# A change to a kernel

A Trainium2 kernel in raw Bass. Each change is traced through the code before it is run; then its result is given, and at the end why.

## The inputs

From the reference program:

~~~python
D_MODEL = 1024
BATCH = 1
SEQ = 256
DEPTH = 1
DEC_BATCH = 8
DEC_SEQ = 4
PAST_LEN = 256
PAGE_SIZE = 128
HEAD_DIM = 64
N_HEADS_MOBA = D_MODEL // (2 * HEAD_DIM)
N_HEADS_WIN = D_MODEL // (2 * HEAD_DIM)
MOBA_BLOCK = 256
MOBA_TOPK = 3
Q_CHUNK = 128
WIN_PATTERNS = ((128, 1), (512, 4), (2048, 16))
WIN_MAX = 2048
BAND_Q = 128
N_EXPERTS = 32
TOP_K = 4
D_EXPERT = D_MODEL
SWIGLU_LIMIT = 7.0
SWIGLU_ALPHA = 1.702
LN_EPS = 1e-5
RMS_EPS = 1e-6
ATTN_SCALE = HEAD_DIM ** -0.5
DN_ALPHA = (2 * DEPTH) ** 0.25
DN_BETA = (8 * DEPTH) ** -0.25
kernel_name = 'hybrid_moba_longnet_moe_step'
~~~

The reference program's inputs, by name, type and shape:

~~~text
x_prompt: float32 [1, 256, 1024]
x_sample: float32 [8, 4, 1024]
cache_k_moba: float32 [1, 20, 128, 8, 64]
cache_v_moba: float32 [1, 20, 128, 8, 64]
state_k_win: float32 [1, 8, 256, 8, 64]
state_v_win: float32 [1, 8, 256, 8, 64]
page_table: int32 [8, 2]
w_in: float32 [1, 1024, 3072]
gn_moba: float32 [1, 512]
gn_win: float32 [1, 512]
w_out: float32 [1, 1024, 1024]
ln1_g: float32 [1, 1024]
ln1_b: float32 [1, 1024]
w_router: float32 [1, 1024, 32]
b_router: float32 [1, 32]
w_gate_up: float32 [1, 32, 1024, 2048]
b_gate_up: float32 [1, 32, 2048]
w_down: float32 [1, 32, 1024, 1024]
b_down: float32 [1, 32, 1024]
ln2_g: float32 [1, 1024]
ln2_b: float32 [1, 1024]
~~~

## The kernel

This version passes the check below. Parts that the changes do not touch are left out, as marked.

~~~python
from contextlib import ExitStack
import numpy as np
import concourse.bass as bass
from concourse import mybir
F32 = mybir.dt.float32
I32 = mybir.dt.int32
U32 = mybir.dt.uint32
ALU = mybir.AluOpType
ACT = mybir.ActivationFunctionType
AXX = mybir.AxisListType.X
D = 1024
KC = D // 128
SEQ = 256
DB, DS = 8, 4
NS = DB * DS
T = SEQ + NS
TILES = ((0, 128), (128, 128), (256, NS))
H, HD = 8, 64
G = 512
PAST = 256
PAGE = 128
E, TOPK = 32, 4
PAIRS = E // 2
SLOTS = 64
CHUNKS = -(-T // SLOTS)
PATTERNS = ((128, 1), (512, 4), (2048, 16))
ALPHA = 2.0 ** 0.25
SCALE = HD ** -0.5
LN_EPS, RMS_EPS = 1e-5, 1e-6
LIMIT, SWISH = 7.0, 1.702
NEG = -1e30
UNITS = 12
RING = 8
VRING, KRING = 6, 4
ORDER = (2, 0, 1)
SLOPES = [2.0 ** (-8.0 * (h + 1) / H) for h in range(H)]
C_ID, C_TRI, C_ONE, C_IOTA = 0, 128, 256, 384
C_SEL = C_IOTA + CHUNKS * SLOTS
C_HEAD = C_SEL + 2 * SLOTS
C_END = C_HEAD + H
A_DIST, A_MASK, A_SAMP = 0, 384, 384 * 3
SW = PAST + NS
A_END = A_SAMP + 4 * SW
def multiplicity(d):
    return sum((d % dil == 0) & (d <= win) for win, dil in PATTERNS)
def seen(d, group):
    n = (d >= 0) * (multiplicity(d) if group else 1)
    return np.where(n > 0, np.log(np.maximum(n, 1)), NEG).astype(np.float32)
def constant_tables():
    keep = np.zeros((128, C_END), np.float32)
    p = np.arange(128)
    keep[:, C_ID:C_ID + 128] = np.eye(128)
    keep[:, C_TRI:C_TRI + 128] = p[:, None] < p[None, :]
    keep[:, C_ONE:C_ONE + 128] = 1
    keep[:, C_IOTA:C_SEL] = np.arange(CHUNKS * SLOTS)
    for n in range(4):
        for e in range(2):
            keep[32 * n + e, C_SEL + e * SLOTS:C_SEL + (e + 1) * SLOTS] = 1
    keep[p, C_HEAD + p // DS % H] = 1
    att = np.zeros((128, A_END), np.float32)
    d = np.concatenate([128 + p[:, None] - np.arange(256), p[:, None] - np.arange(128)], 1)
# ... lines 62 to 65 left out
    for g in range(2):
        for quad in range(2):
# ... lines 68 to 74 left out
            att[:, at:at + SW] = np.maximum(s, NEG)
    return keep, att
class Count:
    def __init__(self, sem):
        self.sem, self.n = sem, 0
    def on(self, ins, by=1):
        ins.then_inc(self.sem, by)
        self.n += by
        return self.n
def build_layer(nc, x_prompt, x_sample, cache_k, cache_v, state_k, state_v, page_table, w_in, gn_moba,
# ... lines 85 to 90 left out
    def place(name, shape, at=None, dt=F32):
        size = 4 * int(np.prod(shape[1:]))
        if at is None:
            at = cursor[0]
            cursor[0] += size + (-size) % 32
        assert at + size <= nc.sbuf_usable_end, (name, at + size - nc.sbuf_usable_end)
        return nc.alloc_sbuf_tensor_at(name, shape, dt, offset=at)
    keep = place("keep", [128, C_END])
    ident, tri, ones = keep[:, C_ID:C_ID + 128], keep[:, C_TRI:C_TRI + 128], keep[:, C_ONE:C_ONE + 128]
    hx = place("hx", [128, 3, D])
    acc_at = cursor[0]
# ... lines 102 to 156 left out
    wblk = place("wblk", [128, 4, KC, 256])
    wout = place("wout", [128, KC, D], at=w_at)
    kT = place("kT", [128, 4, 4, PAST])
    x_at = max(cursor[0] - 4 * KC * T, ring_at + 8 * 16384)
    xT = place("xT", [128, KC, T], at=x_at)
    bank = [nc.alloc_psum_tensor(f"bank{i}", [128, 512], F32) for i in range(8)]
    names = """consts_in x_in pages_in w_in_landed0 w_in_landed1 w_in_landed2 w_in_landed3 wout_in k_landed0 k_landed1
# ... lines 164 to 167 left out
        samp_turned samp_copied samp_mixed samp_taken qblk_ready rms_squared rms_summed rms_rooted outs_normed
        outs_turned outT_ready outT_scaled attended hx_varied hx_scaled hx_rooted upper_ready hx_centred
        hx_ready hx_turned hxT_ready logitsT_done logitsT_ready routed logits_used expo_ready masks_ready
        weights_ready counted comb_turned combT_ready spread_down route_ready unit0 unit1 unit2 unit3 unit4
# ... lines 172 to 175 left out
    sems = {n: nc.alloc_semaphore(n) for n in names}
    S = type("Semaphores", (), sems)
# ... lines 178 to 190 left out
    def columns(n):
        col[0] += n
        assert col[0] <= 512
        return col[0] - n
# ... lines 195 to 201 left out
    def s_(c, n=1, rows=slice(0, 128)):
        return small[rows, c:c + n]
    def spread_over(ap, n):
        return ap.unsqueeze(2).broadcast_to([ap.shape[0], ap.shape[1], n])
# ... lines 206 to 212 left out
    for g, kind, _ in kv_jobs:
        last = copied_at[12 * g + 4 * kind + 7]
        kv_slot.append(max(last, (kv_slot or [0])[-1] + 1))
    def rows_turned(n):
        kind = kv_jobs[n][1]
        return (S.kstage_ready, S.vtok_ready)[kind], sum(k2 == kind for _, k2, _ in kv_jobs[:n + 1])
    STEP0 = 14
    KEYS0 = 24 - STEP0
    STEPS = KEYS0 + 2 * 4 + 3
    assert STEPS >= 2 * H + 3
    def proj_bank(n):
        return 2 + n % 4 if n < 12 else 4 + n % 2
    def keys_at(step):
        m = 2 * (step - KEYS0)
        return (m, m + 1) if 0 <= m < 16 else ()
    def quad_at(step, lag):
        q, r = divmod(step - lag - KEYS0, 2)
        return q if r == 0 and 0 <= q < 4 else None
    def pair_of(p):
        return slice(2 * p, 2 * p + 2) if isinstance(p, int) else bass.ds(p * 2, 2)
    assert 2 * UNITS % RING == 0
    ROUNDS = 2 * UNITS // RING
    def slot_of(odd, u):
        return (UNITS * odd + u - 1) % RING
    def unit_value(m, odd, u):
        return m * (16 * ROUNDS) + 16 * ((UNITS * odd + u - 1) // RING + 1)
    LOGIT_BANK = (7, 2, 7)
    def stored_after(n):
        return 16 * sum(DB if (g, t) == (1, 2) else 1 for g in range(2) for t in range(3) if 3 * g + t < n)
    COPIES = 16 * (2 * DB + 5 + DB)
    block = ctx.enter_context(nc.Block())
    def skip(eng, sem, i, n, first=0):
        eng.wait_ge(sem, i * n + first)
        eng.sem_inc(sem, n)
# ... lines 247 to 264 left out
    def _(sp):
# ... lines 266 to 268 left out
        def load_w_in(n):
            if n >= 4:
                sp.wait_ge(S.projected, 2 * (n - 3))
            c = 256 * block_order[n]
            sp.dma_start(wblk[:, n % 4], w_in_v[:, :, c:c + 256]).then_inc(w_landed[n % 4], 16)
        for n in range(4):
            load_w_in(n)
        def load_keys(m, ap_of, ring_of, sem):
            g, quad, b4 = key_jobs[m]
            b = 4 * quad + b4
            if g == 0:
                for c in range(2):
                    sp.dma_start(ring_of[:, c, :], ap_of[0][bass.ds(page[2 * b + c], 1), :, :].rearrange(
                        "a p n -> p (a n)")).then_inc(sem, 16)
            else:
                for c in range(2):
                    sp.dma_start(ring_of[:, c, :], ap_of[1][b, :, c, :]).then_inc(sem, 16)
        def load_k(m):
            if m >= KRING:
                sp.wait_ge(S.keys_turned, 2 * (m - KRING + 1))
            load_keys(m, (pages_k, win_k), kring[:, m % KRING], k_landed[m % KRING])
        def load_v(m):
            if m >= VRING:
                sp.wait_ge(S.samp_mixed, (m - VRING) // 4 + 1)
            load_keys(m, (pages_v, win_v), vring[:, m % VRING], v_landed[m % VRING])
# ... lines 294 to 301 left out
        def load_unit(p, odd, u, to=None, sem=None):
            slot = slot_of(odd, u)
            dst = (ring[slot] if to is None else to)[:, :].rearrange("p (e n) -> p e n", e=2)
            if u < 8:
                src = w_gate_up[0, pair_of(p), 128 * u:128 * u + 128, :].rearrange("e p n -> p e n")
            else:
                v = 256 * (u - 8)
                src = w_down[0, pair_of(p), v:v + 256, :].rearrange("e (p c) n -> p e (c n)", c=2)
            sp.dma_start(dst, src).then_inc(unit_in[slot] if sem is None else sem, 16)
        def load_bias(p):
            src = b_gate_up[0, pair_of(p), :].rearrange("e (n c) -> e n c", c=512)
            for n in range(4):
                sp.dma_start(bias_rows[32 * n:32 * n + 2, :], src[:, n, :]).then_inc(S.bias_in, 16)
        load_bias(0)
        k_next, v_next = KRING, VRING
        for ks, vs, quarter in ((4, 0, 0), (2, 0, 1), (2, 4, 2), (4, 4, 3), (0, 2, None)):
# ... lines 318 to 323 left out
            if quarter is not None:
                sp.wait_ge(S.projected, 24)
                c = slice(2 * quarter, 2 * quarter + 2)
                sp.dma_start(wout[:, c, :], w_out_v[:, c, :]).then_inc(S.wout_in, 16)
        sp.wait_ge(S.samp_summed, 4)
        sp.wait_ge(S.head_summed, 16)
# ... lines 330 to 349 left out
        def unit_free(m, odd, u):
            before = UNITS * odd + u - RING
            if before < 0:
                m, before = m - 1, before + 2 * UNITS
            i, u = m * 2 + before // UNITS, before % UNITS
            if u == 7:
                sp.wait_ge(S.gate_up_done, i * 4 + 4)
            elif u == 11:
                sp.wait_ge(S.down_done, i + 1)
            else:
                sp.wait_ge(S.unit_used, i * (UNITS - 2) + (u + 1 if u < 7 else u))
        def load_units(m, odd, us):
            for u in us:
                unit_free(m, odd, u)
                load_unit(m * 2 + odd, odd, u)
        def next_bias(i):
            sp.wait_ge(S.bias_used, i + 1)
            load_bias(i + 1)
# ... lines 368 to 375 left out
        def more(i, p, c, m, odd):
            sp.wait_ge(S.bias_used, i)
            load_bias(p)
            for u in range(UNITS):
                unit_free(m, odd, u)
                load_unit(p, odd, u)
        def none(i, m, odd):
            sp.wait_ge(S.bias_used, i)
            sp.sem_inc(S.bias_in, 64)
            for u in range(UNITS):
                unit_free(m, odd, u)
                sp.sem_inc(unit_in[slot_of(odd, u)], 16)
# ... lines 388 to 396 left out
    def _(pool):
        n_k = n_v = 0
        state_rows = iter([(b, *sd) for b in range(DB) for sd in ((state_k, k_win_s), (state_v, v_win_s))])
        def copy_state(n):
            for _ in range(n):
                b, src, dst = next(state_rows)
                pool.dma_start(dst[0, b, 0:PAST].rearrange("s h d -> s (h d)"),
                               src[0, b].rearrange("s h d -> s (h d)")).then_inc(S.copies_out, 16)
        def block_queries(g):
            pool.wait_ge(S.proj_copied, copied_at[12 * g + 3])
            for j in range(4):
                for half in range(2):
                    r = slice(64 * half, 64 * half + 64)
                    nc.gpsimd.tensor_copy(
                        qblk[r, g, :, j, 8 * j + 4 * half:8 * j + 4 * half + 4],
                        qkvT[r, 12 * g + j, SEQ:T].rearrange("p (b q) -> p b q", b=DB)).then_inc(S.qblk_ready, 1)
# ... lines 413 to 440 left out
        def add_bias(x, t, gained, done, nth):
            n = TILES[t][1]
            for half in range(2):
                c = slice(512 * half, 512 * half + 512)
                pool.wait_ge(gained, 2 * nth + half + 1)
                nc.gpsimd.tensor_tensor(x[0:n, t, c], x[0:n, t, c], ln_b[0:n, c], ALU.add).then_inc(done, 1)
        pool.wait_ge(S.ln1_in, 32)
        for nth, t in enumerate(ORDER):
            add_bias(hx, t, S.hx_gained, S.hx_ready, nth)
        pool.wait_ge(S.ln2_in, 32)
        for nth, t in enumerate(ORDER):
            add_bias(acc, t, S.y_gained, S.y_normed, nth)
    @block.tensor
    def _(pe):
        def turn(out, in_):
            return nc.tensor.transpose(out, in_, ident[0:in_.shape[0], 0:in_.shape[0]])
        pe.wait_ge(S.consts_in, 16)
        pe.wait_ge(S.x_in, 48)
        for k in range(KC):
            if k >= 2:
                pe.wait_ge(S.xT_ready, k - 1)
            for t, (t0, n) in enumerate(TILES):
                ins = turn(bank[k % 2][:, t0:t0 + n], hx[0:n, t, 128 * k:128 * k + 128])
            ins.then_inc(S.x_turned, 1)
        pe.wait_ge(S.xT_ready, KC)
        def turn_kv(n):
            g, kind, t = kv_jobs[n]
            t0, rows = TILES[t]
            ft = 12 * g + 4 + 4 * kind
            pe.wait_ge(S.proj_copied, copied_at[ft + 3])
            if n >= 2:
                pe.wait_ge(*rows_turned(n - 2))
            elif n == 1:
                pe.wait_ge(S.gn_ready, 1)
            for j in range(4):
                ins = turn(bank[6 + n % 2][0:rows, 128 * j:128 * j + 128], qkvT[:, ft + j, t0:t0 + rows])
            ins.then_inc(S.kv_turned, 1)
        def project(n):
            blk = n // 2
            if n % 2 == 0:
                pe.wait_ge(w_landed[blk % 4], 16 * (blk // 4 + 1))
            banks = 4 if n < 12 else 2
            if n >= 4:
                pe.wait_ge(S.proj_copied, n - banks + 1)
            for k in range(KC):
                ins = nc.tensor.matmul(bank[proj_bank(n)][:, 0:T],
                                       wblk[:, blk % 4, k, 128 * (n % 2):128 * (n % 2) + 128], xT[:, k, :],
                                       start=(k == 0), stop=(k == KC - 1))
            ins.then_inc(S.projected, 1)
        def head_scores(n):
            g, h = divmod(n, H)
            r = slice(64 * (h % 2), 64 * (h % 2) + 64)
            pe.wait_ge(S.proj_copied, copied_at[12 * g + 4 + h // 2])
            q, k = qkvT[r, 12 * g + h // 2, :], qkvT[r, 12 * g + 4 + h // 2, :]
            if n >= 2:
                pe.wait_ge(S.head_summed, n - 1)
            nc.tensor.matmul(bank[n % 2][:, 0:256], q[:, 128:256], k[:, 0:256], start=True, stop=True)
            nc.tensor.matmul(bank[n % 2][:, 256:384], q[:, 0:128], k[:, 0:128],
                             start=True, stop=True).then_inc(S.head_scored, 1)
        def head_turn(n):
            pe.wait_ge(S.head_exped, 2 * n + 2)
            if n:
                pe.wait_ge(S.probs_copied, n)
            for c in range(3):
                ins = turn(bank[2][:, 128 * c:128 * c + 128], headP[:, n % 2, 128 * c:128 * c + 128])
            ins.then_inc(S.probs_turned, 1)
        def head_mix(n):
            g, h = divmod(n, H)
            pe.wait_ge(S.probs_copied, n + 1)
            pe.wait_ge(S.vtok_ready, 3 * g + 2)
            if n:
                pe.wait_ge(S.head_taken, n)
            P, out = headPT[:, n % 2, :], bank[3]
            v = [vtok[:, t, g, 64 * h:64 * h + 64] for t in range(2)]
            nc.tensor.matmul(out[:, 0:64], P[:, 256:384], v[0], start=True, stop=True)
            nc.tensor.matmul(out[:, 64:128], P[:, 0:128], v[0], start=True, stop=False)
            nc.tensor.matmul(out[:, 64:128], P[:, 128:256], v[1], start=False, stop=True).then_inc(S.head_mixed, 1)
        def turn_keys(m):
            pe.wait_ge(k_landed[m % KRING], 32 * (m // KRING + 1))
            for c in range(2):
                if m:
                    pe.wait_ge((S.keys_copied_act, S.keys_copied_dve)[c], m)
                else:
                    pe.wait_ge(S.proj_copied, 24)
                for j in range(4):
                    ins = turn(bank[4 + c][:, 128 * j:128 * j + 128], kring[:, m % KRING, c, 128 * j:128 * j + 128])
                ins.then_inc(S.keys_turned, 1)
        def samp_scores(q):
            g, quad = divmod(q, 2)
            if q:
                pe.wait_ge(S.samp_summed, q)
            else:
                pe.wait_ge(S.kstage_ready, 6)
                pe.wait_ge(S.vtok_ready, 6)
                pe.wait_ge(S.qblk_ready, 16)
            pe.wait_ge(S.keys_copied_act, 4 * q + 4)
            pe.wait_ge(S.keys_copied_dve, 4 * q + 4)
            for part in range(2):
                for j in range(4):
                    for b4 in range(4):
                        out = bank[6][32 * b4:32 * b4 + 32, 0:PAST] if part == 0 else bank[6][32 * b4:32 * b4 + 32, PAST:SW]
                        k = kT[:, b4, j, :] if part == 0 else qkvT[:, 12 * g + 4 + j, SEQ:T]
                        ins = nc.tensor.matmul(out, qblk[:, g, 4 * quad + b4, j, :], k, start=(j == 0), stop=(j == 3),
                                               tile_position=(0, 32 * b4))
            ins.then_inc(S.samp_scored, 1)
        def samp_turn(q):
            pe.wait_ge(S.samp_scaled, q + 1)
            if q:
                pe.wait_ge(S.samp_taken, q)
            turn(bank[7][:, 0:128], sampP[:, 0:128])
            turn(bank[7][:, 128:256], sampP[:, 128:256])
            turn(bank[7][0:NS, 256:384], sampP[:, 256:SW]).then_inc(S.samp_turned, 1)
        def samp_mix(q):
            g = q // 2
            pe.wait_ge(S.samp_copied, 2 * q + 2)
            for b4 in range(4):
                m = 4 * q + b4
                pe.wait_ge(v_landed[m % VRING], 32 * (m // VRING + 1))
            for c in range(3):
                for b4 in range(4):
                    p = slice(32 * b4, 32 * b4 + 32)
                    lhs = sampPT[:, c, p] if c < 2 else sampPT[0:NS, 2, p]
                    rhs = vring[:, (4 * q + b4) % VRING, c, :] if c < 2 else vtok[0:NS, 2, g, :]
                    ins = nc.tensor.matmul(bank[7][p, :], lhs, rhs, start=(c == 0), stop=(c == 2),
                                           tile_position=(0, 32 * b4))
            ins.then_inc(S.samp_mixed, 1)
        for slot in range(STEP0 + STEPS):
            if slot < 24:
                project(slot)
            if slot == 1:
                pe.wait_ge(S.gn_in, 32)
                turn(bank[7][:, 0:KC], gn_rows[:, :]).then_inc(S.gn_turned, 1)
            if slot in kv_slot:
                turn_kv(kv_slot.index(slot))
            s = slot - STEP0
            keys = keys_at(s)
            if 0 <= s < 2 * H:
                head_scores(s)
            if quad_at(s, 2) is not None:
                samp_scores(quad_at(s, 2))
            if keys:
                turn_keys(keys[0])
            if 1 <= s <= 2 * H:
                head_turn(s - 1)
            if keys:
                turn_keys(keys[1])
            if 2 <= s <= 2 * H + 1:
                head_mix(s - 2)
            if quad_at(s, 4) is not None:
                samp_mix(quad_at(s, 4))
            if quad_at(s, 3) is not None:
                samp_turn(quad_at(s, 3))
        pe.wait_ge(S.outs_normed, 1)
        for k in range(KC):
            if k >= 2:
                pe.wait_ge(S.outT_ready, k - 1)
            turn(bank[k % 2][:, 0:128], otok[:, 0, 128 * k:128 * k + 128])
            turn(bank[k % 2][:, 128:256], otok[:, 1, 128 * k:128 * k + 128]).then_inc(S.outs_turned, 1)
        pe.wait_ge(S.outs_normed, 2)
        for q in range(4):
            turn(bank[2 + q][0:64, 0:128], otS[:, q, :]).then_inc(S.outs_turned, 1)
        pe.wait_ge(S.wout_in, 64)
        def out_product(t, between=()):
            t0, rows = TILES[t]
            order = [(k, half) for half in range(2) for k in range(KC)] if t == 1 else \
                    [(k, half) for k in range(KC) for half in range(2)]
            for n, (k, half) in enumerate(order):
                out = bank[6 + half][NS * half:NS * half + NS, :] if t == 2 else bank[2 + 2 * t + half]
                ins = nc.tensor.matmul(out[:, :], xT[:, k, t0:t0 + rows], wout[:, k, 512 * half:512 * half + 512],
                                       start=(k == 0), stop=(k == KC - 1))
                if n == 15 or (t, n) == (1, 7):
                    ins.then_inc(S.attended, 1)
                if between and n in (10, 12, 14):
                    between[(n - 10) // 2]()
        def turn_hx(nth):
            t = ORDER[nth]
            rows = TILES[t][1]
            for a in range(2):
                pe.wait_ge(S.hx_ready, 2 * nth + a + 1)
                if nth:
                    pe.wait_ge(S.hxT_ready, 2 * nth)
                for k in range(4 * a, 4 * a + 4):
                    ins = turn(bank[a][:, 128 * (k % 4):128 * (k % 4) + rows], hx[0:rows, t, 128 * k:128 * k + 128])
                ins.then_inc(S.hx_turned, 1)
        def logits_product(nth):
            t0, rows = TILES[ORDER[nth]]
            if nth == 0:
                pe.wait_ge(S.router_in, 32)
                pe.wait_ge(S.upper_ready, 1)
            for k in range(KC):
                if k % 4 == 0:
                    pe.wait_ge(S.hxT_ready, 2 * nth + k // 4 + 1)
                ins = nc.tensor.matmul(bank[6][0:E, t0:t0 + rows], wrt[:, k, :], xT[:, k, t0:t0 + rows],
                                       start=(k == 0), stop=(k == KC - 1))
            ins.then_inc(S.logitsT_done, 1)
        def turn_logits(nth):
            t = ORDER[nth]
            t0, rows = TILES[t]
            pe.wait_ge(S.logitsT_ready, nth + 1)
            turn(bank[LOGIT_BANK[nth]][0:rows, E * t:E * t + E], lgT[:, t0:t0 + rows]).then_inc(S.routed, 1)
        def stages(nth):
            return [lambda f=f: f(nth) for f in (turn_hx, logits_product, turn_logits)]
        pe.wait_ge(S.outT_scaled, 1)
        out_product(2)
        pe.wait_ge(S.outT_ready, KC)
        out_product(0, stages(0))
        out_product(1, stages(1))
        for stage in stages(2):
            stage()
        pe.wait_ge(S.masks_ready, 3)
        for t, (t0, rows) in enumerate(TILES):
            for s in range(t + 1):
                r = TILES[s][1]
                lhs = (tri if s == t else ones)[0:r, 0:rows]
                nc.tensor.matmul(bank[3][0:rows, E * t:E * t + E], lhs, mask3[0:r, s, :], start=(s == 0), stop=(s == t))
        for s in range(3):
            r = TILES[s][1]
            ins = nc.tensor.matmul(bank[3][0:32, 3 * E:4 * E], ones[0:r, 0:32], mask3[0:r, s, :], start=(s == 0), stop=(s == 2))
        ins.then_inc(S.counted, 1)
        def turn_comb():
            pe.wait_ge(S.weights_ready, 3)
            for t, (t0, rows) in enumerate(TILES):
                ins = turn(bank[4][0:E, t0:t0 + rows], comb[0:rows, t, :])
            ins.then_inc(S.comb_turned, 1)
        def add_biases():
            pe.wait_ge(S.combT_ready, 1)
            pe.wait_ge(S.bdn_in, 16)
            for j in range(6):
                t, half = divmod(j, 2)
                t0, rows = TILES[t]
                if j >= 2:
                    pe.wait_ge(S.added, j - 1)
                nc.tensor.matmul(bank[4 + half][0:rows, :], combT[:, t0:t0 + rows],
                                 bdn[:, 512 * half:512 * half + 512], start=True, stop=True).then_inc(S.spread_down, 1)
        def gather(i, turned_before):
            pe.wait_ge(S.picked, i * 2 + 1)
            if turned_before is not None:
                pe.wait_ge(S.actT_ready, turned_before)
            for a in range(2):
                for k in range(4 * a, 4 * a + 4):
                    for t, (t0, rows) in enumerate(TILES):
                        ins = nc.tensor.matmul(bank[6 + a][:, 128 * (k % 4):128 * (k % 4) + 128],
                                               hx[0:rows, t, 128 * k:128 * k + 128], pick[0:rows, t, :],
                                               start=(t == 0), stop=(t == 2))
                ins.then_inc(S.gathered, 1)
        def gate_up(i, m, odd, between={}):
            pe.wait_ge(S.xg_ready, i * 2 + 2)
            pe.wait_ge(S.act_ready, i * 4)
            pe.wait_ge(S.bias_in, i * 64 + 64)
            for n in range(4):
                r = slice(32 * n, 32 * n + 2)
                for e in range(2):
                    ins = nc.tensor.matmul(bank[n][64 * e:64 * e + 64, :],
                                           keep[r, C_SEL + SLOTS * e:C_SEL + SLOTS * (e + 1)],
                                           bias_rows[r, :], start=True, stop=False, tile_position=(32 * n, 64 * e))
            ins.then_inc(S.bias_used, 1)
            for k in range(KC):
                w = ring[slot_of(odd, k)]
                if isinstance(i, int) and i == 0 and k == 0:
                    w = first
                    pe.wait_ge(S.first_in, 16)
                else:
                    pe.wait_ge(unit_in[slot_of(odd, k)], unit_value(m, odd, k))
                for n in range(4):
                    for e in range(2):
                        ins = nc.tensor.matmul(bank[n][64 * e:64 * e + 64, :], xg[:, k, 64 * e:64 * e + 64],
                                               w[:, 2048 * e + 512 * n:2048 * e + 512 * n + 512],
                                               start=False, stop=(k == KC - 1))
                    if k == KC - 1:
                        ins.then_inc(S.gate_up_done, 1)
                if k < KC - 1:
                    ins.then_inc(S.unit_used, 1)
                if k in between:
                    between[k]()
        def turn_weights(i, copied_before):
            pe.wait_ge(S.picked, i * 2 + 2)
            pe.wait_ge(S.xg_ready, copied_before)
            for t, (t0, rows) in enumerate(TILES):
                ins = turn(bank[6][:, t0:t0 + rows], pickw[0:rows, t, :])
            ins.then_inc(S.pickw_turned, 1)
        def turn_act(i, copied_before):
            for a in range(2):
                pe.wait_ge(S.act_ready, i * 4 + (2 * a + 2))
                if a == 0:
                    pe.wait_ge(S.xg_ready, copied_before)
                else:
                    pe.wait_ge(S.spread_ready, i + 1)
                for j in range(4 * a, 4 * a + 4):
                    f = 256 * (j // 2)
                    ins = turn(bank[7 - a][:, 128 * (j % 4):128 * (j % 4) + 128], up[:, f + j % 2:f + 256:2])
                ins.then_inc(S.act_turned, 1)
        def down(i, m, odd):
            pe.wait_ge(S.added, i * 6 + 6)
            for v in range(4):
                u = 8 + v
                w = ring[slot_of(odd, u)]
                pe.wait_ge(unit_in[slot_of(odd, u)], unit_value(m, odd, u))
                pe.wait_ge(S.actT_ready, i * 2 + (1 if v < 2 else 2))
                for c in range(2):
                    j = 2 * v + c
                    for half in range(2):
                        for e in range(2):
                            at = 2048 * e + 1024 * c + 512 * half
                            ins = nc.tensor.matmul(bank[4 + half][64 * e:64 * e + 64, :], actT[:, j, 64 * e:64 * e + 64],
                                                   w[:, at:at + 512], start=(j == 0), stop=(j == KC - 1))
                if v < 3:
                    ins.then_inc(S.unit_used, 1)
            ins.then_inc(S.down_done, 1)
        def combine(i):
            pe.wait_ge(S.y_ready, i * 2 + 2)
            pe.wait_ge(S.spread_ready, i + 1)
            for j in range(6):
                t, half = divmod(j, 2)
                t0, rows = TILES[t]
                if j >= 2:
                    pe.wait_ge(S.added, i * 6 + (6 + j - 1))
                nc.tensor.matmul(bank[4 + half][0:rows, :], spread[:, t0:t0 + rows], ybuf[:, 512 * half:512 * half + 512],
                                 start=True, stop=True).then_inc(S.mixed, 1)
        def finish(i, m, odd, m_next):
            gather(i + 1, i * 2)
            turn_weights(i, i * 2 + 3)
            turn_act(i, i * 2 + 4)
            down(i, m, odd)
            gate_up(i + 1, m_next, 1 - odd, {3: lambda: combine(i)})
        gather(0, None)
        pe.wait_ge(S.route_ready, 1)
        gate_up(0, 0, 0, {1: turn_comb, 3: add_biases})
        with pe.Fori(0, PAIRS // 2 - 1) as m:
            finish(m * 2, m, 0, m)
            finish(m * 2 + 1, m, 1, m + 1)
        last = PAIRS - 1
        finish(last - 1, last // 2, 0, last // 2)
        turn_weights(last, 2 * last + 1)
        turn_act(last, 2 * last + 2)
        down(last, last // 2, 1)
        combine(last)
        def more(i, p, c, m, odd):
            gather(i, i * 2)
            gate_up(i, m, odd)
            turn_weights(i, i * 2 + 1)
            turn_act(i, i * 2 + 2)
            down(i, m, odd)
            combine(i)
        def none(i, m, odd):
            for sem, n in ((S.gathered, 2), (S.bias_used, 1), (S.unit_used, UNITS - 2), (S.gate_up_done, 4),
                           (S.pickw_turned, 1), (S.act_turned, 2), (S.down_done, 1), (S.mixed, 6)):
                skip(pe, sem, i, n)
        further_passes(pe, more, none)
    @block.scalar
    def _(act):
        act.dma_start(keep[:, :], keep_table).then_inc(S.consts_in, 16)
        act.dma_start(page_sb[:, :], page_table.rearrange("b j -> (b j)").unsqueeze(0)).then_inc(S.pages_in, 16)
        act.dma_start(gn_rows[0:4, :], gn_moba.rearrange("a (k p) -> (a k) p", p=128)).then_inc(S.gn_in, 16)
        act.dma_start(gn_rows[4:8, :], gn_win.rearrange("a (k p) -> (a k) p", p=128)).then_inc(S.gn_in, 16)
        def copy(out, in_, **kw):
            return nc.scalar.activation(out, in_, ACT.Copy, **kw)
        def k_rows(n):
            g, kind, t = kv_jobs[n]
            rows = TILES[t][1]
            done = 3 * g + t
            act.wait_ge(S.kv_turned, n + 1)
            if done:
                act.wait_ge(S.kstage_stored, stored_after(done))
            copy(kstage[0:rows, :], bank[6 + n % 2][0:rows, :]).then_inc(S.kstage_ready, 1)
        def copy_keys(m):
            act.wait_ge(S.keys_turned, 2 * m + 1)
            if m >= 4:
                act.wait_ge(S.samp_scored, m // 4)
            copy(kT[:, m % 4, :, 0:128], bank[4][:, :].rearrange("p (j c) -> p j c", j=4)).then_inc(S.keys_copied_act, 1)
        for slot in range(STEP0 + STEPS):
            if slot < 24:
                act.wait_ge(S.projected, slot + 1)
                copy(qkvT[:, tile_order[slot], :], bank[proj_bank(slot)][:, 0:T]).then_inc(S.proj_copied, 1)
            if slot == 3:
                act.dma_start(att[:, :], att_table).then_inc(S.att_in, 16)
            if slot == 5:
                act.dma_start(ln_g[:, :], ln1_g[0:1, :].broadcast_to([128, D])).then_inc(S.ln1_in, 16)
                act.dma_start(ln_b[:, :], ln1_b[0:1, :].broadcast_to([128, D])).then_inc(S.ln1_in, 16)
            if slot in kv_slot and kv_jobs[kv_slot.index(slot)][1] == 0:
                k_rows(kv_slot.index(slot))
            s = slot - STEP0
            keys = keys_at(s)
            if keys:
                copy_keys(keys[0])
            if 0 <= s < 2 * H:
                act.wait_ge(S.head_maxed, 2 * s + 2)
                if s >= 2:
                    act.wait_ge(S.probs_turned, s - 1)
                for t, cols in ((0, slice(256, 384)), (1, slice(0, 256))):
                    nc.scalar.activation(headP[:, s % 2, cols], headS[:, s % 2, cols], ACT.Exp, bias=s_(c_max + 2 * s + t),
                                         accum_out=s_(c_sum + 2 * s + t)).then_inc(S.head_exped, 1)
            if keys:
                copy_keys(keys[1])
            if 1 <= s <= 2 * H:
                m = s - 1
                act.wait_ge(S.probs_turned, m + 1)
                if m >= 2:
                    act.wait_ge(S.head_mixed, m - 1)
                copy(headPT[:, m % 2, :], bank[2][:, 0:384]).then_inc(S.probs_copied, 1)
            if 3 <= s <= 2 * H + 2:
                m = s - 3
                act.wait_ge(S.head_taken, m + 1)
                for t in range(2):
                    if m or t:
                        act.wait_ge(S.rms_squared, 2 * m + t)
                    nc.scalar.activation(s_(c_junk, 64), otok[:, t, 64 * m:64 * m + 64], ACT.Square,
                                         accum_out=s_(c_ssq + 16 * t + m)).then_inc(S.rms_squared, 1)
            q = quad_at(s, 3)
            if q is not None:
                act.wait_ge(S.samp_turned, q + 1)
                if q:
                    act.wait_ge(S.samp_mixed, q)
                copy(sampPT[:, 0:2, :], bank[7][:, 0:256].rearrange("p (c q) -> p c q", c=2)).then_inc(S.samp_copied, 1)
                copy(sampPT[0:NS, 2, :], bank[7][0:NS, 256:384]).then_inc(S.samp_copied, 1)
            q = quad_at(s, 2)
            if q is not None:
                act.wait_ge(S.samp_maxed, q + 1)
                if q:
                    act.wait_ge(S.samp_turned, q)
                nc.scalar.activation(sampP[:, :], sampS[:, :], ACT.Exp, bias=s_(c_smax + q),
# ... lines 861 to 868 left out
        def root(t, varied, rooted, nth):
            mv = s_(c_mv + 4 * t, 4, slice(0, TILES[t][1]))
            act.wait_ge(varied, nth + 1)
            nc.scalar.activation(mv[:, 1:2], mv[:, 1:2], ACT.Sqrt).then_inc(rooted, 1)
        def normalise(x, t, scaled, centred, nth):
            n = TILES[t][1]
            mv = s_(c_mv + 4 * t, 4, slice(0, n))
            act.wait_ge(scaled, nth + 1)
            for half in range(2):
                c = slice(512 * half, 512 * half + 512)
                nc.scalar.activation(x[0:n, t, c], x[0:n, t, c], ACT.Identity, bias=mv[:, 2:3],
                                     scale=mv[:, 1:2]).then_inc(centred, 1)
        def copy_logits(nth):
            t0, rows = TILES[ORDER[nth]]
            for a in range(2):
                act.wait_ge(S.hx_turned, 2 * nth + a + 1)
                copy(xT[:, 4 * a:4 * a + 4, t0:t0 + rows],
                     bank[a][:, :].rearrange("p (k c) -> p k c", k=4)[:, :, 0:rows]).then_inc(S.hxT_ready, 1)
            act.wait_ge(S.logitsT_done, nth + 1)
            copy(lgT[:, t0:t0 + rows], bank[6][0:E, t0:t0 + rows]).then_inc(S.logitsT_ready, 1)
        act.wait_ge(S.attended, 1)
        copy(upper[:, :], bank[7][NS:2 * NS, :]).then_inc(S.upper_ready, 1)
        for nth, t in enumerate(ORDER):
            root(t, S.hx_varied, S.hx_rooted, nth)
            normalise(hx, t, S.hx_scaled, S.hx_centred, nth)
            copy_logits(nth)
        act.wait_ge(S.logits_used, 3)
        nc.scalar.activation(s_(c_exp, 12), s_(c_diff, 12), ACT.Exp).then_inc(S.expo_ready, 1)
        def take_gathered(i):
            for a in range(2):
                act.wait_ge(S.gathered, i * 2 + (a + 1))
                copy(xg[:, 4 * a:4 * a + 4, :], bank[6 + a][:, :].rearrange("p (k s) -> p k s", k=4)).then_inc(S.xg_ready, 1)
        def sigmoids(i):
            for n in range(4):
                c = slice(256 * n, 256 * n + 256)
                act.wait_ge(S.clipped, i * 4 + (n + 1))
                nc.scalar.activation(sig[:, c], gate[:, c], ACT.Sigmoid, scale=SWISH).then_inc(S.sigmoided, 1)
        def take_turned(i):
            act.wait_ge(S.pickw_turned, i + 1)
            copy(spread[:, :], bank[6][:, 0:T]).then_inc(S.spread_ready, 1)
            for a in range(2):
                act.wait_ge(S.act_turned, i * 2 + (a + 1))
                copy(actT[:, 4 * a:4 * a + 4, :], bank[7 - a][:, :].rearrange("p (k s) -> p k s", k=4)).then_inc(
                    S.actT_ready, 1)
        def take_down(i):
            act.wait_ge(S.down_done, i + 1)
            for half in range(2):
                copy(ybuf[:, 512 * half:512 * half + 512], bank[4 + half][:, :]).then_inc(S.y_ready, 1)
# ... lines 917 to 927 left out
        def more(i, p, c, m, odd):
            take_gathered(i)
            sigmoids(i)
            take_turned(i)
            take_down(i)
        def none(i, m, odd):
            for sem, n in ((S.xg_ready, 2), (S.sigmoided, 4), (S.spread_ready, 1), (S.actT_ready, 2), (S.y_ready, 2)):
                skip(act, sem, i, n)
# ... lines 936 to 943 left out
    def _(dve):
        step = Count(S.dve_done)
        def link(ins):
            dve.wait_ge(step.sem, step.on(ins))
        V = nc.vector
# ... lines 949 to 956 left out
        def v_rows(n):
            g, kind, t = kv_jobs[n]
            rows = TILES[t][1]
            dve.wait_ge(S.kv_turned, n + 1)
            V.tensor_copy(vtok[0:rows, t, g, :], bank[6 + n % 2][0:rows, :]).then_inc(S.vtok_ready, 1)
        def head_front(n):
# ... lines 963 to 972 left out
            for t, cols in ((0, slice(256, 384)), (1, slice(0, 256))):
                V.tensor_reduce(s_(c_max + 2 * n + t), headS[:, s, cols], AXX, ALU.max, negate=True).then_inc(S.head_maxed, 1)
        def head_back(n):
            s = n % 2
            dve.wait_ge(S.head_exped, 2 * n + 2)
            link(V.reciprocal(s_(c_rec + 2 * n, 2), s_(c_sum + 2 * n, 2)))
            dve.wait_ge(S.head_mixed, n + 1)
            link(V.tensor_scalar(otok[:, 0, 64 * n:64 * n + 64], bank[3][:, 0:64], s_(c_rec + 2 * n), None, ALU.mult))
            V.tensor_scalar(otok[:, 1, 64 * n:64 * n + 64], bank[3][:, 64:128], s_(c_rec + 2 * n + 1), None,
                            ALU.mult).then_inc(S.head_taken, 1)
        def rms(a, o, nth, sem):
            link(V.tensor_scalar(a, a, 1.0 / HD, RMS_EPS, ALU.mult, ALU.add))
            dve.sem_inc(S.rms_summed, 1)
            dve.wait_ge(S.rms_rooted, nth)
            link(V.reciprocal(a, a))
            V.tensor_tensor(o, o, spread_over(a, HD), ALU.mult).then_inc(sem, 1)
        def rms_of_prompt():
            dve.wait_ge(S.rms_squared, 32)
            rms(s_(c_ssq, 32), otok[:, :, :].rearrange("p t (h d) -> p (t h) d", h=2 * H), 1, S.outs_normed)
        heads = keep[:, C_HEAD:C_HEAD + H]
        def copy_keys(m):
            dve.wait_ge(S.keys_turned, 2 * m + 2)
            if m >= 4:
                dve.wait_ge(S.samp_scored, m // 4)
            V.tensor_copy(kT[:, m % 4, :, 128:256], bank[5][:, :].rearrange(
                "p (j c) -> p j c", j=4)).then_inc(S.keys_copied_dve, 1)
        for slot in range(STEP0 + STEPS):
# ... lines 1000 to 1017 left out
            if q is not None:
# ... lines 1019 to 1023 left out
                dve.wait_ge(S.samp_summed, q + 1)
                V.tensor_reduce(s_(c_smax + q), sampS[:, :], AXX, ALU.max, negate=True).then_inc(S.samp_maxed, 1)
            if s == 2 * H + 3:
                rms_of_prompt()
# ... lines 1028 to 1049 left out
        def variance(t, varied):
            n = TILES[t][1]
            mv = s_(c_mv + 4 * t, 4, slice(0, n))
            link(V.bn_aggr(mv[:, 0:2], s_(c_stat + 12 * t, 12, slice(0, n)).rearrange("p (a c) -> p a c", a=2)))
            V.tensor_scalar(mv[:, 1:2], mv[:, 1:2], LN_EPS, None, ALU.add).then_inc(varied, 1)
        def scales(t, nth, rooted, scaled):
            mv = s_(c_mv + 4 * t, 4, slice(0, TILES[t][1]))
            dve.wait_ge(rooted, nth + 1)
            link(V.reciprocal(mv[:, 1:2], mv[:, 1:2]))
            V.scalar_tensor_tensor(mv[:, 2:3], mv[:, 0:1], -1.0, mv[:, 1:2], ALU.mult, ALU.mult).then_inc(scaled, 1)
        def gain(x, t, nth, centred, gained):
            n = TILES[t][1]
            for half in range(2):
                c = slice(512 * half, 512 * half + 512)
                dve.wait_ge(centred, 2 * nth + half + 1)
                V.tensor_tensor(x[0:n, t, c], x[0:n, t, c], ln_g[0:n, c], ALU.mult).then_inc(gained, 1)
        def attended(nth):
# ... lines 1067 to 1070 left out
            for half in range(2):
# ... lines 1072 to 1075 left out
                link(V.bn_stats(s_(c_stat + 12 * t + 6 * half, 6, slice(0, n)), hx[0:n, t, c]))
            variance(t, S.hx_varied)
            scales(t, nth, S.hx_rooted, S.hx_scaled)
            gain(hx, t, nth, S.hx_centred, S.hx_gained)
# ... lines 1080 to 1085 left out
        def choose(nth):
# ... lines 1087 to 1094 left out
            link(V.tensor_copy(idx[:, t, :], idx_u[:, t, :]))
            link(V.tensor_tensor(chosen[:, t], keep[:, C_IOTA:C_IOTA + E].unsqueeze(1).broadcast_to([128, TOPK, E]),
                                 spread_over(idx[:, t, 0:TOPK], E), ALU.is_equal))
            V.tensor_reduce(mask3[:, t, :], chosen[:, t].rearrange("p k e -> p e k"), AXX, ALU.add).then_inc(S.masks_ready, 1)
            dve.wait_ge(S.masks_ready, nth + 1)
            link(V.tensor_scalar(posm[0:n, t, :], mask3[0:n, t, :], -4096.0, 4096.0, ALU.mult, ALU.add))
        def slot_numbers():
            dve.wait_ge(S.counted, 1)
            places = bank[3][:, 0:2 * E].rearrange("p (t e) -> p t e", t=2)
            step.on(V.tensor_tensor(posm[:, 0:2, :], posm[:, 0:2, :], places, ALU.add))
            step.on(V.tensor_tensor(posm[0:NS, 2, :], posm[0:NS, 2, :], bank[3][0:NS, 2 * E:3 * E], ALU.add))
            dve.wait_ge(step.sem, step.n)
# ... lines 1107 to 1119 left out
        def largest_counts():
            cnt = s_(c_cnt, 17, slice(0, 1))
            link(V.tensor_reduce(cnt[:, 0:16], bank[3][0:1, 3 * E:4 * E].rearrange("p (a b) -> p a b", b=2), AXX, ALU.max))
            link(V.tensor_reduce(cnt[:, 16:17], cnt[:, 0:16], AXX, ALU.max))
            V.tensor_copy(counts[0:1, 0:17], cnt).then_inc(S.route_ready, 1)
# ... lines 1125 to 1133 left out
        slot_numbers()
        iota = keep[:, C_IOTA:C_SEL]
        per_slot = [128, 3, 2, SLOTS]
        pick4, pickw4 = (a[:, :, :].rearrange("p t (e s) -> p t e s", e=2) for a in (pick, pickw))
        def pick_slots(i, p, c):
            dve.wait_ge(S.gathered, i * 2)
            dve.wait_ge(S.picked, i * 2)
            slots = iota[:, bass.ds(c * SLOTS, SLOTS)] if not isinstance(c, int) else iota[:, c * SLOTS:(c + 1) * SLOTS]
            V.tensor_tensor(pick4, slots.unsqueeze(1).unsqueeze(1).broadcast_to(per_slot),
                            posm[:, :, pair_of(p)].unsqueeze(3).broadcast_to(per_slot), ALU.is_equal).then_inc(S.picked, 1)
        def weigh_slots(i, p):
            dve.wait_ge(S.pickw_turned, i)
            dve.wait_ge(S.picked, i * 2 + 1)
            V.tensor_tensor(pickw4, pick4, comb[:, :, pair_of(p)].unsqueeze(3).broadcast_to(per_slot),
                            ALU.mult).then_inc(S.picked, 1)
# ... lines 1149 to 1164 left out
        def add_mixed(i):
            for j in range(6):
                t, half = divmod(j, 2)
                n = TILES[t][1]
                c = slice(512 * half, 512 * half + 512)
                dve.wait_ge(S.mixed, i * 6 + (j + 1))
                dve.wait_ge(S.added, i * 6 + (j + 1))
                V.tensor_tensor(acc[0:n, t, c], acc[0:n, t, c], bank[4 + half][0:n, :], ALU.add).then_inc(S.added, 1)
        def start_sums():
            for j in range(6):
                t, half = divmod(j, 2)
                n = TILES[t][1]
                c = slice(512 * half, 512 * half + 512)
                dve.wait_ge(S.spread_down, j + 1)
                V.scalar_tensor_tensor(acc[0:n, t, c], hx[0:n, t, c], ALPHA, bank[4 + half][0:n, :],
                                       ALU.mult, ALU.add).then_inc(S.added, 1)
# ... lines 1181 to 1197 left out
        def more(i, p, c, m, odd):
            pick_slots(i, p, c)
            weigh_slots(i, p)
            swiglu(i)
            add_mixed(i)
            dve.wait_ge(S.added, i * 6 + 12)
            dve.sem_inc(S.pass_added, 1)
        def none(i, m, odd):
            for sem, n in ((S.picked, 2), (S.clipped, 4), (S.dve_moe, 8), (S.act_ready, 4), (S.added, 6)):
                skip(dve, sem, i, n, 6 if sem is S.added else 0)
# ... lines 1208 to 1210 left out
        def y_statistics(t):
            n = TILES[t][1]
            for half in range(2):
                step.on(V.bn_stats(s_(c_stat + 12 * t + 6 * half, 6, slice(0, n)), acc[0:n, t, 512 * half:512 * half + 512]))
            dve.wait_ge(step.sem, step.n)
        def y_variance(nth):
            y_statistics(ORDER[nth])
            variance(ORDER[nth], S.y_varied)
        def y_scales(nth):
            scales(ORDER[nth], nth, S.y_rooted, S.y_scaled)
        def y_gain(nth):
            gain(acc, ORDER[nth], nth, S.y_centred, S.y_gained)
# ... lines 1223 to 1232 left out
_INS = ["x_prompt", "x_sample", "cache_k_moba", "cache_v_moba", "state_k_win", "state_v_win", "page_table",
        "w_in", "gn_moba", "gn_win", "w_out", "ln1_g", "ln1_b", "w_router", "b_router",
        "w_gate_up", "b_gate_up", "w_down", "b_down", "ln2_g", "ln2_b"]
_OUTS = [(1, SEQ, D), (DB, DS, D), (1, 1, SEQ, H, HD), (1, 1, SEQ, H, HD), (1, DB, DS, H, HD), (1, DB, DS, H, HD),
         (1, 1, SEQ, H, HD), (1, 1, SEQ, H, HD), (1, DB, PAST + DS, H, HD), (1, DB, PAST + DS, H, HD)]
def kernel(**inputs):
# ... lines 1239 to 1244 left out
    for name, a in given.items():
        a = np.ascontiguousarray(a)
        arrays[f"in_{name}"] = a
        args.append(nc.dram_tensor(f"in_{name}", a.shape, mybir.dt.from_np(a.dtype), kind="ExternalInput").ap())
    for i, shape in enumerate(_OUTS):
        args.append(nc.dram_tensor(f"out_{i}", shape, F32, kind="ExternalOutput").ap())
# ... lines 1251 to 1254 left out
~~~

## The check

Each version is built for the chip and then run in the instruction-level simulator with its race detector on. The run must end, and the outputs must be finite and agree with the reference within bounds. A version can fail by a data race, a semaphore race, a deadlock, NaN or inf, wrong values, a read of memory that it has not written, or a refusal by the build. The simulator fills memory that was never written with NaN and refuses most reads of bytes that still belong to an earlier tile. The race detector takes semaphore waits and drains, with what follows from them, as order. Queue order serves between TensorE's matmuls and transposes, except in the row-tile case below; on another engine it does not order a compute instruction's write after an earlier compute instruction's read, whatever the distance. It also counts as data races, when nothing orders them, two engines on one PSUM bank and 32-partition quadrant, reads included; two matmuls from different row tiles of one tiling mode into one bank and quadrant; and two Pool instructions in which different Q7 cores both read or both write the same 16 partitions, the cores being counted from each operand's start partition. A wait on an engine's compute instruction covers its earlier compute instructions. Most reads of SBUF or PSUM bytes last written under another tensor's name are refused, padding included.

## Change 1, to the kernel above

~~~diff
--- before.py
+++ after.py
@@ -640,13 +640,19 @@
             turn(bank[LOGIT_BANK[nth]][0:rows, E * t:E * t + E], lgT[:, t0:t0 + rows]).then_inc(S.routed, 1)
         def stages(nth):
             return [lambda f=f: f(nth) for f in (turn_hx, logits_product, turn_logits)]
+        def keep_warm(n, spare, tiles_done):
+            pe.wait_ge(S.hx_varied, tiles_done)
+            for _ in range(n):
+                nc.tensor.matmul(bank[spare][:, :], ident, wout[:, 0, 0:512], start=True, stop=True)
         pe.wait_ge(S.outT_scaled, 1)
         out_product(2)
         pe.wait_ge(S.outT_ready, KC)
         out_product(0, stages(0))
         out_product(1, stages(1))
+        keep_warm(7, 3, 2)
         for stage in stages(2):
             stage()
+        keep_warm(2, 4, 3)
         pe.wait_ge(S.masks_ready, 3)
         for t, (t0, rows) in enumerate(TILES):
             for s in range(t + 1):
@@ -657,6 +663,7 @@
             r = TILES[s][1]
             ins = nc.tensor.matmul(bank[3][0:32, 3 * E:4 * E], ones[0:r, 0:32], mask3[0:r, s, :], start=(s == 0), stop=(s == 2))
         ins.then_inc(S.counted, 1)
+        keep_warm(1, 4, 3)
         def turn_comb():
             pe.wait_ge(S.weights_ready, 3)
             for t, (t0, rows) in enumerate(TILES):
~~~

### Trace

1. The hunks, in order.
   - Hunk 1 adds `keep_warm(n, spare, tiles_done)`. It waits `S.hx_varied >= tiles_done`, then issues n matmuls of `ident` against `wout[:, 0, 0:512]` into `bank[spare][:, :]`, with no increment.
   - It is called as (7, 3, 2) after `out_product(1, ...)` and as (2, 4, 3) after `stages(2)`.
   - Hunk 2 calls (1, 4, 3) after the `S.counted` matmuls.

2. Is the operand shape legal? `ident` is [128, 128] F32 in SBUF, the rhs is [128, 512] F32, and the output is 512 fp32, 2048 bytes, one bank. The PSUM page of the Trainium skill allows exactly one bank. K and M are both 128, so no row tiling arises.

3. Does (7, 3, 2) overwrite bank 3 before it is read? `bank[2 + 2 * t + half]` gives bank 3 for t=0, half=1. ORDER is (2, 0, 1), so t=0 is nth=1. `attended` is partly left out, but its `link(V.bn_stats(... hx[0:n, t, c]))` precedes `variance(t, S.hx_varied)`, so value 2 comes after tile 0's DVE work on both halves. `LOGIT_BANK[1]` is 2, not 3. The bank is free.

4. Bank 4 at (2, 4, 3): t=1, half 0, is tile nth=2. `hx_varied` 3 covers DVE's use of banks 4 and 5. Next come the single matmul after `counted`, then `turn_comb` into `bank[4][0:E]`, all on TensorE, whose matmuls complete in program order. The `counted` groups start with `start=True` in bank 3, so the junk there is overwritten where read. Bank 3 reads by `slot_numbers` do not meet the third call, which uses bank 4.

5. Can the waits deadlock? Value 2 is needed for `hx_ready` of nth=1, already awaited inside `stages(1)`. Value 3 needs DVE's third tile, fed by `attended` = 4, whose increments precede both calls. `hx_varied` rises only by one per tile. No cycle appears.

6. Who else owns the bytes of `wout`? Its old last reader was the last matmul of `out_product(1)`, at n=15, which raises `S.attended`. The new reads come after that. `wout = place("wout", [128, KC, D], at=w_at)` is an overlay: 8*1024*4 = 32768 bytes, the size of `wblk` (4*8*256*4 = 32768), and its loads wait `S.projected, 24`, the last use of `wblk`. This fits `w_at` being the start of `wblk`, though that line is left out.

7. Does the expert ring cover that region? `x_at = max(cursor[0] - 4 * KC * T, ring_at + 8 * 16384)`, so the ring is 131072 bytes and xT sits at its end or later. With kT 16384 bytes, wout would be [cursor-49152, cursor-16384). If the first arm ties, xT starts at cursor-9216, and slot 5 is [cursor-58368, cursor-41984), slots 6 and 7 following. `wout[:, 0, 0:512]` is [cursor-49152, cursor-47104), inside slot 5. With the second arm larger, the ring reaches higher still. For the ring to miss `wout`, it would have to end 39936 bytes below xT, which fits badly with SBUF of about 208 KiB that also holds `hx`, `acc` and the MoE buffers.

8. What orders a ring load after the new reads? `load_unit(p, odd, u)` writes `ring[slot]`, u=6 going to slot 5, and `gate_up(0)` consumes units 1 to 7 from slots 0 to 6. Unit 0 alone has the separate buffer `first`, since its slot 7 frees late. The SP lines for these first loads (330 to 349) are left out. The printed PE code offers as release of `wout` only `attended`, which fires before the new matmuls. The new matmuls carry no `then_inc`, and `counted` is the first later PE semaphore that would cover the first two calls. The third call follows even `counted`; the next PE increment after it is `gathered`.

9. First trip: the seventh warm matmul may run while SP, released by `attended` = 4, writes unit 6 over the same 2048 bytes. Middle trip: (2, 4, 3) reads after a whole normalisation of tile 1, when the DMA may have landed, so the bytes could carry the ring's name. Last trip: the one after `counted` is later still. The skill's DMA page says completion is known only by semaphore, and none is waited on in either direction here.

10. Weighing: the banks, values and waits close. The riskiest access is the read of `wout[:, 0, 0:512]` after `S.attended` has already released it. No printed line closes it, while the layout suggests a ring slot lies on it. The earliest form is an unordered DMA write against the TensorE read; a read under a stale name would follow. The unseen `w_at` and SP waits leave room for a pass. The forecast is a data race.

Verdict before the run: it fails with a data race (chance of passing: 35 in 100).

### Result

The version failed with a data race.

~~~text
RaceCondition: Single-core race (core 0)
WRITE(ring5_78) without proper synchronization with prior op READ(wout_108) which is PE instruction #818, but this WRITE is only synchronized with PE instructions through #811. The current op is SDMA packets on HWDGE queue of SP (qSPDynamicHW) engines 0,1,2,3,4,5,6,7,8,9,10,11,12,13,14,15 (#96 on engine 0).
Prior Instruction I-2473 :  PE Matmult out=[dt.float32@bank3_set:[[512, 128], [1, 512]]] in=[dt.float32@wout_108_set:[[8192, 128], [1, 512]], dt.float32@keep_49_set:[[840, 128], [1, 128]]] start_tensor_calc=True stop_tensor_calc=True tile_size=(128, 128) tile_position=(0, 0) 
Current Instruction I-461 :  SP DMACopy wait:S[attended]>=4 out=[dt.float32@ring5_78_set:[[4096, 128], [2048, 2], [1, 2048]]] in=[dt.float32@in_w_gate_up_set+1572864:[[2048, 128], [2097152, 2], [1, 2048]]] queue=qSPDynamicHW mode=Copy oob_is_err=True cce_op=AluOpType.bypass single_packet=False ant_dge_precooked=True  update:S[unit5]+=16
  Fil
~~~

## Trying a fix

Step 9's first trip: PE #818, seventh after `attended`'s #811, reads `wout_108`; SP writes `ring5_78` after `attended`>=4, source offset 1572864 = 6*128*2048, unit 6. All three calls share the line. `keep`, read until the last `pick_slots`, supplies 512 lasting columns without delaying the loads.

~~~diff
--- before.py
+++ after.py
@@ -644,5 +644,5 @@
             pe.wait_ge(S.hx_varied, tiles_done)
             for _ in range(n):
-                nc.tensor.matmul(bank[spare][:, :], ident, wout[:, 0, 0:512], start=True, stop=True)
+                nc.tensor.matmul(bank[spare][:, :], ident, keep[:, 0:512], start=True, stop=True)
         pe.wait_ge(S.outT_scaled, 1)
         out_product(2)
~~~

Every added matmul now reads only `keep`, loaded before `consts_in` and 840 columns wide, so columns 0 to 511 are written and no ring load should touch them. Shape, count and waits stay. The remaining risk is a hidden PSUM race on banks 3 or 4, but `hx_varied` 2 and 3 follow the linked vector work on those tiles, and `turn_comb` follows on TensorE. A pass is likely. Chance of passing: 91 in 100.

The patched version passed the check.

The run confirms that `keep[:, 0:512]` removes the race and that banks 3 and 4 hide none; it was not run on a chip. It cures the fault for all three calls with no added order, and all ten added matmuls keep their place. One correction: `keep` is not read only until the last `pick_slots`, since `gate_up` later reads `keep[r, C_SEL + SLOTS * e:C_SEL + SLOTS * (e + 1)]`. The forecast's vector order rests partly on left-out lines of `attended`.

## Why change 1 failed

A wait on an engine's compute instruction covers that instruction and its earlier compute instructions, as the check states, not later ones. Before the change SP's wait on `attended` was enough: `if n == 15 or (t, n) == (1, 7)` put the last increment on the final reader of `wout`.

On a chip the overlap is equally unordered, but the warm products land in banks 3 and 4 and are overwritten by `start=True` matmuls where they are later read; the stale or torn operand would likely change no output. Not run.

The trace in hindsight. The forecast was right. Steps 6 to 8 decided it. Step 7 placed slot 5 over `wout` by a layout guess and step 8 rested on unprinted SP lines; the message settles both. Step 8's `counted` is the first increment to cover the first two calls together; `hx_turned` in `stages(2)` already covers the first. The stale-name read in step 9 was never tested: the failing run stopped at the race, and the patched version no longer reads `wout` there.

To carry over. When a change adds a read of bytes that another buffer reuses, find what the next writer of those bytes waits for, and check that some wait, directly or through other waits, covers the new read.
